# A change to a kernel

A Trainium2 kernel in Tile. Each change is traced through the code before it is run; then its result is given, and at the end why.

## The inputs

From the reference program:

~~~python
D_MODEL = 1024
BATCH = 1
SEQ = 1024
DEPTH = 2
CTX_LEN = 256
GRID_W = 64
N_MIXERS = 3
ROPE_BASE = 10000.0
EPS = 1e-6
BLOCK = 128
A_HEADS = 16
A_KV_HEADS = 4
A_GROUP = A_HEADS // A_KV_HEADS
A_HEAD_DIM = D_MODEL // A_HEADS
A_WIDTH = A_HEADS * A_HEAD_DIM
A_KV_WIDTH = A_KV_HEADS * A_HEAD_DIM
A_IN = 2 * A_WIDTH + 2 * A_KV_WIDTH
WINDOW = 128
B_HEADS = 16
B_NOPE = 64
B_ROPE = 32
B_V = 64
B_Q_LORA = D_MODEL // 2
B_KV_LORA = D_MODEL // 4
B_WIDTH = B_HEADS * B_V
B_IN = B_Q_LORA + B_KV_LORA + B_ROPE + B_WIDTH
C_INNER = 2 * D_MODEL
C_HEAD_DIM = 64
C_HEADS = C_INNER // C_HEAD_DIM
C_GROUPS = 4
C_HPG = C_HEADS // C_GROUPS
C_STATE = 128
C_CONV_K = 3
C_CHUNK = 128
C_CONV_DIM = C_INNER + 2 * C_GROUPS * C_STATE
C_IN = C_INNER + C_CONV_DIM + 2 * C_HEADS
DT_MIN = 1e-3
DT_MAX = 1e-1
kernel_name = "hybrid_interleaved_swa_mla_ssd_prefix_ctx"
F32 = jnp.float32
_drawn_inputs = setup_inputs
def setup_inputs(seed: int = 0) -> dict:
    key = jax.random.key(seed)
    ks = iter(jax.random.split(key, 40))
    def nrm(shape, scale):
        return jax.random.normal(next(ks), shape, jnp.float32) * scale
    def gain(shape):
        return 1.0 + nrm(shape, 0.05)
    D = D_MODEL
    n_a, n_b, n_c = (len(range(k, DEPTH, N_MIXERS)) for k in range(N_MIXERS))
    dt_cols = jnp.where(jnp.arange(C_IN) >= C_INNER + C_CONV_DIM, 0.1, 1.0).astype(jnp.float32)
    dt0 = jnp.exp(jax.random.uniform(next(ks), (n_c, 2, C_HEADS), jnp.float32, math.log(DT_MIN), math.log(DT_MAX)))
    a_init = jax.random.uniform(next(ks), (n_c, 2, C_HEADS), jnp.float32, 1.0, 16.0)
    return {
        "x": nrm((BATCH, SEQ, D), 1.0),
        "c": nrm((BATCH, D), 1.0),
        "ctx": nrm((BATCH, CTX_LEN, D), 1.0),
        "c_ctx": nrm((D,), 1.0),
        "ada_w": nrm((DEPTH, D, 3 * D), 0.5 * D ** -0.5),
        "ada_b": nrm((DEPTH, 3 * D), 0.02),
        "norm_g": gain((DEPTH, D)),
        "final_g": gain((D,)),
        "a_w_in": nrm((n_a, D, A_IN), D ** -0.5),
        "a_sink": nrm((n_a, A_HEADS), 1.0),
        "a_w_out": nrm((n_a, A_WIDTH, D), A_WIDTH ** -0.5),
        "b_w_in": nrm((n_b, D, B_IN), D ** -0.5),
        "b_q_norm": gain((n_b, B_Q_LORA)),
        "b_w_uq": nrm((n_b, B_Q_LORA, B_HEADS * (B_NOPE + B_ROPE)), B_Q_LORA ** -0.5),
        "b_kv_norm": gain((n_b, B_KV_LORA)),
        "b_w_ukv": nrm((n_b, B_KV_LORA, B_HEADS * (B_NOPE + B_V)), B_KV_LORA ** -0.5),
        "b_w_out": nrm((n_b, B_WIDTH, D), B_WIDTH ** -0.5),
        "c_w_in": nrm((n_c, D, C_IN), D ** -0.5) * dt_cols,
        "c_conv_w": nrm((n_c, C_CONV_K, C_CONV_DIM), C_CONV_K ** -0.5),
        "c_conv_b": nrm((n_c, C_CONV_DIM), 0.02),
        "c_dt_bias": dt0 + jnp.log(-jnp.expm1(-dt0)),
        "c_a_log": jnp.log(a_init),
        "c_d": 1.0 + nrm((n_c, C_HEADS), 0.1),
        "c_norm": gain((n_c, C_INNER)),
        "c_w_out": nrm((n_c, C_INNER, D), C_INNER ** -0.5),
    }
def setup_inputs(seed=0):
    import zlib
    import numpy as np
    out = dict(_drawn_inputs(seed))
    spreads = {}
    factors = {'ctx': 4.702,
     'ada_b': 8.0,
     'norm_g': 8.0,
     'a_sink': 8.0,
     'b_q_norm': 8.0,
     'b_w_uq': 4.357,
     'b_kv_norm': 8.0}
    for name, (base, spread) in spreads.items():
        noise = np.random.default_rng([zlib.crc32(name.encode()), seed]).standard_normal(out[name].shape)
        drawn = base * np.exp(spread * noise) if base else spread * noise
        out[name] = __import__('jax').numpy.asarray(drawn.astype(out[name].dtype))
    for name, factor in factors.items():
        out[name] = (out[name] * factor).astype(out[name].dtype)
    return out
~~~

## The kernel

This version passes the check below. Parts that the changes do not touch are left out, as marked.

~~~python
from contextlib import ExitStack
import numpy as np
import concourse.bass as bass
import concourse.tile as tile
from concourse import mybir
from concourse._compat import with_exitstack
F32 = mybir.dt.float32
F32R = mybir.dt.float32r
BF16 = mybir.dt.bfloat16
AF = mybir.ActivationFunctionType
ALU = mybir.AluOpType
AX = mybir.AxisListType
PSUM = bass.MemoryType.PSUM
DRAM = bass.MemoryType.DRAM
D = 1024
SEQ = 1024
CTX = 256
TOK = SEQ + CTX
NT = TOK // 128
NP = TOK // 256
EPS = 1e-6
KB = 256
R_KB = 152
F_KB = 52
# ... lines 25 to 27 left out
class Ring:
    def __init__(self, arena, offs_kb, words):
        self.bufs = [arena[:, int(o * KB) : int(o * KB) + words] for o in offs_kb]
        self.i = 0
    def next(self):
        b = self.bufs[self.i % len(self.bufs)]
        self.i += 1
        return b
def shp(ap, *dims):
    n = 1
    for d in dims:
        n *= d
    ap = ap[:, 0:n]
    if len(dims) == 1:
        return ap
    names = "abcdefg"[: len(dims)]
    kw = {c: d for c, d in zip(names[1:], dims[1:])}
    return ap.rearrange("p (" + " ".join(names) + ") -> p " + " ".join(names), **kw)
@with_exitstack
def kernel_body(ctx: ExitStack, tc: tile.TileContext, t, out, dbg=None):
    nc = tc.nc
    dbg = dbg or {}
    cpool = ctx.enter_context(tc.tile_pool(name="cpool", bufs=1))
    dpool = ctx.enter_context(tc.tile_pool(name="dpool", bufs=1, space=DRAM))
    ppool = ctx.enter_context(tc.tile_pool(name="ppool", bufs=1, space=PSUM))
    PB = ppool.tile([128, 8, 512], F32, name="PB")
    R = cpool.tile([128, R_KB * KB], F32R, name="arena_r")
    F = cpool.tile([128, F_KB * KB], F32, name="arena_f")
    ident = cpool.tile([128, 128], F32, name="ident")
    small = cpool.tile([128, 512], F32, name="small")
    krF = cpool.tile([128, NT, 32], F32, name="krF")
    q0_d = dpool.tile([4, 2, 2, 64, NT, 2, 128], F32, name="q0_d")
    g0_d = dpool.tile([8, 128, TOK], F32, name="g0_d")
    x1_d = dpool.tile([TOK, D], F32, name="x1_d")
    qn_d = dpool.tile([8, 128, 2, SEQ], F32, name="qn_d")
    qr_d = dpool.tile([4, 128, 2, SEQ], F32, name="qr_d")
    g1_d = dpool.tile([8, 128, SEQ], F32, name="g1_d")
    og_d = dpool.tile([8, 128, SEQ], F32, name="og_d")
    gate_d = dpool.tile([2, 2, D], F32, name="gate_d")
    load = nc.sync.dma_start
    load2 = nc.scalar.dma_start
    def r_at(kb, *dims):
        n = int(np.prod(dims))
        return shp(R[:, int(kb * KB) : int(kb * KB) + n], *dims)
    def f_at(kb, *dims):
        n = int(np.prod(dims))
        return shp(F[:, int(kb * KB) : int(kb * KB) + n], *dims)
    _so = [0]
    def sm(n):
        o = _so[0]
        _so[0] += n
        assert _so[0] <= 512
        return small[:, o : o + n]
    class Banks:
        def __init__(self, *banks):
            self.banks = banks
            self.i = 0
        def __call__(self):
            b = self.banks[self.i % len(self.banks)]
            self.i += 1
            if isinstance(b, int):
                return PB[:, b, :]
            return PB[:, b[0] : b[0] + 2, :].rearrange("p a b -> p (a b)")
    pss = Banks(0, 1, 2, 3, 4, 5)
    pst = Banks(6, 7)
    def split(hi, lo, src, lo_eng=None):
        nc.scalar.copy(hi, src)
        (lo_eng or nc.vector).tensor_sub(lo, src, hi.bitcast(F32))
    def mm3(o, a, b, first, last):
        (ah, al), (bh, bl) = a, b
        nc.tensor.matmul(o, ah, bh, start=first, stop=False)
        nc.tensor.matmul(o, al, bh, start=False, stop=False)
        nc.tensor.matmul(o, ah, bl, start=False, stop=last)
    cc = sm(16)
    load(out=cc, in_=t["cc"])
# ... lines 103 to 109 left out
    const = sm(2)
# ... lines 111 to 116 left out
        load2(out=ident, in_=t["ident"])
        load2(out=adab, in_=t["adab_col"].rearrange("p (l j) -> p l j", l=2))
        load2(out=ng, in_=t["norm_g_col"].rearrange("p (l j) -> p l j", l=2))
        load2(out=nsink, in_=t["a_sink"].partition_broadcast(128))
# ... lines 121 to 136 left out
        load(out=x, in_=src)
# ... lines 138 to 154 left out
    def build_h(p, xt, hT, A, B, fast=False, ks=range(8)):
        w = 1 if p == 0 else 0
        for k in ks:
            nc.vector.tensor_scalar(xt[:, k, :], xt[:, k, :], A[:, k, w : w + 1], B[:, k, w : w + 1], ALU.mult, ALU.add)
            if k % 2:
                hi = hT[:, 0, k - 1 : k + 1, :]
                nc.scalar.copy(hi, xt[:, k - 1 : k + 1, :])
                eng = nc.vector if fast or k % 4 == 1 else nc.gpsimd
# ... lines 163 to 173 left out
    sm_ring8 = SmallRing(6, 8)
    def load_w(dst, src, stage, nk, n, lo_eng=None, col0=0, k0=0):
# ... lines 176 to 200 left out
    ev = Ring(F, [38, 40, 42, 44, 46], 512)
# ... lines 202 to 217 left out
        for _, fn in todo:
            fn()
    def fetch(bi):
        wt[bi] = r_at(wst[bi % 2], 2, 8, 256)
        src = w_in[:, blocks[bi] : blocks[bi] + 256].rearrange("(k p) n -> p k n", p=128)
        got = []
        def get(i):
            got.append(shp(stg.next(), 2, 256))
            load(out=got[i], in_=src[:, 2 * i : 2 * i + 2, :])
        def cut(i):
            ks = slice(2 * i, 2 * i + 2)
            split(wt[bi][:, 0, ks, :], wt[bi][:, 1, ks, :], got[i], nc.gpsimd)
        def second():
            cut(0)
            get(3)
            cut(1)
            cut(2)
        for i in range(3):
            get(i)
        later(1, second)
        later(2, lambda: cut(3))
    ada0 = AdaLN(0)
    ada1 = AdaLN(1)
    def ada_vec():
        stage = Ring(F, [14, 16, 18, 20], 512)
        acc = Ring(F, [22, 24, 26, 28], 512)
# ... lines 244 to 280 left out
        ps = pss()
# ... lines 282 to 309 left out
    def proj_t(bi, gp, c):
        W, c0 = wt[bi], blocks[bi]
        ps = PB[:, 4, :] if (bi, gp) == (9, 0) else pss()
# ... lines 313 to 379 left out
    rbr = Ring(F, [42, 47], 256)
# ... lines 381 to 391 left out
    psv = Banks(5)
    def load_wo(Wo, src, ring, engs):
        i = 0
        for k in range(8):
            for c in range(2):
                st = ring.next()
                load(out=st, in_=src[k * 128 : k * 128 + 128, c * 512 : c * 512 + 512])
                cs = slice(c * 512, c * 512 + 512)
                split(Wo[k][:, 0, cs], Wo[k][:, 1, cs], st, engs[i % len(engs)])
                i += 1
    ORDER = (2, 0, 3, 1, 4, 5, 6, 7, 8, 9)
    class UnitA:
# ... lines 404 to 423 left out
        def prep(self):
            ti, g = self.ti, self.g
            self.gt = shp(gr.next(), 2, 128)
            load(out=self.gt, in_=g0_d[2 * g : 2 * g + 2, :, ti * 128 : ti * 128 + 128].rearrange("c p n -> p c n"))
            self.mx, self.nm, self.den, self.esk = sm_ring(), sm_ring(), sm_ring(), sm_ring()
        def score(self, h):
            g, qT = self.g, self.qT
# ... lines 431 to 435 left out
            parts = [(nl, 256, 0, 0)]
            if nl:
                parts.append((0, nl, self.k0 * 128, (self.k0 - (self.ti - 1)) * 128))
            mx = None
            nm = self.nm[:, h : h + 1]
            for i, (po, n, ko, mo) in enumerate(parts):
                S = pss3()[:, 0:n]
# ... lines 443 to 445 left out
                mx = nm if i == len(parts) - 1 else self.mx[:, h : h + 1]
# ... lines 447 to 457 left out
        def post2(self):
            den = self.den
# ... lines 460 to 463 left out
        def T(self, ci):
            pt = shp(pst3(), 4, 128)
# ... lines 466 to 470 left out
        def PV(self, ci):
            if ci == 0:
                self.pv = psv()
            PT = self.PT.pop(ci)
            for s in range(2):
                nc.tensor.matmul(
                    self.pv, V[:, self.chunks[ci], self.g, :], PT[:, s],
                    start=ci == 0 and s == 0, stop=ci == self.m - 1 and s == 1,
                )
        def fin(self, og):
            self.og = og
            pvv = self.pv.rearrange("p (j e q) -> p j e q", j=2, e=2)
            o, o2 = shp(or1.next(), 2, 128), shp(or2.next(), 2, 128)
            for e, a, b in ((0, 0, 64), (1, 64, 0)):
                nc.scalar.copy(o[a : a + 64], pvv[b : b + 64, :, e, :])
                nc.scalar.copy(o2[a : a + 64], pvv[a : a + 64, :, e, :])
            self.o, self.o2 = o, o2
        def fin2(self, fast=False):
            g, og = self.g, self.og
            o, o2 = self.o, self.o2
            rt = shp(pst3(), 4, 128)
            for j in range(2):
                nc.tensor.transpose(rt[:, j, :], self.rb[:, j * 128 : j * 128 + 128], ident)
            rs = shp(rtr.next(), 2, 128)
            eng = nc.vector if fast else nc.gpsimd
            eng.tensor_add(o, o, o2)
            nc.vector.tensor_mul(rs, rt[:, 0:2, :], self.gt)
            eng.tensor_mul(o, o, rs)
            hi = og[:, 0, 2 * g : 2 * g + 2, :]
            eng.tensor_copy(hi, o)
            eng.tensor_sub(og[:, 1, 2 * g : 2 * g + 2, :], o, hi.bitcast(F32))
    def outproj(ti, og, last=False):
        x = xr0.next()
        load(out=x, in_=src0(ti))
        gate = gx if ti >= 2 else gc
        cs = [slice(c * 512, c * 512 + 512) for c in range(2)]
# ... lines 507 to 509 left out
        ps = [None, None]
        for c, ka, kb in order:
# ... lines 512 to 521 left out
        load(out=x1_d[ti * 128 : ti * 128 + 128, :], in_=x)
    units = [UnitA(ti, g) for ti in ORDER for g in range(4)]
    def wo_load():
# ... lines 525 to 527 left out
        for i in range(len(pieces) + 3):
            if i < len(pieces):
                k, cs = pieces[i]
# ... lines 531 to 533 left out
            if i >= 3:
                k, cs, st = staged.pop(0)
# ... lines 536 to 541 left out
    wo_fill = wo_load()
# ... lines 543 to 546 left out
        for _ in range(n):
# ... lines 548 to 555 left out
    parts = [(p, b) for h in range(2) for p in range(2) for b in (2 * h, 2 * h + 1)]
# ... lines 557 to 559 left out
    def ada_load(h, k):
        aw[h, k] = shp(awr.next(), 2, 512)
        src = t["ada_w"][0, k * 128 : k * 128 + 128, 0 : 2 * D].rearrange("p (a c) -> p a c", a=2)
        load(out=aw[h, k], in_=src[:, :, h * 512 : h * 512 + 512])
# ... lines 564 to 575 left out
        load(out=xn[i][0], in_=src0(i))
# ... lines 577 to 581 left out
    def scale(i, eng):
# ... lines 583 to 585 left out
        else:
            eng.tensor_scalar_mul(x, x, st[:, 2:3])
    def bank(g):
        return shp(PB[:, g % 4, :], 2, 256)
    def turn(g):
        p, b = parts[g]
        for kk in range(2):
            for j in range(2):
                c0 = (2 * b + kk) * 128
                nc.tensor.transpose(
                    bank(g)[:, kk, j * 128 : j * 128 + 128], xn[2 * p + j][0][:, c0 : c0 + 128], ident
                )
    def h_part(g):
        p, b = parts[g]
        w = 1 if p == 0 else 0
        hs[g] = shp(hr.next(), 2, 256)
        for kk in range(2):
            k = 2 * b + kk
            sa, sb = ada0.A[:, k, w : w + 1], ada0.B[:, k, w : w + 1]
            nc.vector.tensor_scalar(hs[g][:, kk], bank(g)[:, kk], sa, sb, ALU.mult, ALU.add)
        nc.scalar.copy(hT[p][:, 0, 2 * b : 2 * b + 2, :], hs[g])
    def h_low(g, eng):
        p, b = parts[g]
        ks = slice(2 * b, 2 * b + 2)
        eng.tensor_sub(hT[p][:, 1, ks, :], hs[g], hT[p][:, 0, ks, :].bitcast(F32))
    def v_part(g):
        p, b = parts[g]
        h, W = hT[p], wt[0]
        for j in range(2):
            js = slice(j * 128, j * 128 + 128)
            o = PB[:, 4 + p % 2, j * 256 : j * 256 + 256]
            for k in (2 * b, 2 * b + 1):
                mm3(o, [h[:, s, k, js] for s in range(2)], [W[:, s, k, :] for s in range(2)], k == j == 0, j == 1 and k == 7)
        if b == 3:
            o = PB[:, 4 + p % 2, :].rearrange("p (j h d) -> p j h d", j=2, h=4)
            vs = V[:, 2 * p : 2 * p + 2]
            for j in range(2):
                nc.scalar.copy(vs[:, j, :, 0:64], o[:, j])
            for j in range(2):
                nc.vector.tensor_sub(vs[:, j, :, 64:128], o[:, j], vs[:, j, :, 0:64].bitcast(F32))
    wt[0] = r_at(wst[0], 2, 8, 256)
    def w0_load(i):
        w0[i] = shp(w0r.next(), 2, 256)
        load(out=w0[i], in_=w_in[256 * i : 256 * i + 256, 1280:1536].rearrange("(k p) n -> p k n", p=128))
    def w0_cut(i):
        ks = slice(2 * i, 2 * i + 2)
        split(wt[0][:, 0, ks, :], wt[0][:, 1, ks, :], w0[i], nc.vector if i % 2 else nc.gpsimd)
# ... lines 633 to 653 left out
    for i in range(2):
        scale(i, nc.vector)
# ... lines 656 to 673 left out
    scale(2, nc.vector)
    h_part(1)
    scale(3, nc.vector)
# ... lines 677 to 705 left out
    for g in range(4, NG + 2):
# ... lines 707 to 711 left out
        if g == 5:
            scale(4, nc.vector)
            scale(5, nc.vector)
        if g in (7, 11):
            norm(g - 1 if g < 8 else 8)
        if g in (8, 12):
            norm(7 if g < 10 else 9)
            scale(6 if g < 10 else 8, nc.vector)
        if g in (9, 13):
            scale(7 if g < 10 else 9, nc.scalar)
# ... lines 722 to 725 left out
        if g == 7:
            next_item()
            fetch(1)
# ... lines 729 to 733 left out
        if g == 12:
            load(out=cosa, in_=t["cos_a"])
            load(out=sina, in_=t["sin_a"])
# ... lines 737 to 739 left out
    in_order = tc.manual_schedule()
    in_order.__enter__()
    for bi, gp, c in order:
        next_item()
        if bi + 1 < 10 and bi + 1 not in started:
            started.add(bi + 1)
            fetch(bi + 1)
        steps(ada_steps, 1 if gp and blocks[bi] < 1536 else 2)
        if (bi, gp, c) == (9, 2, 0):
            load2(out=mask, in_=t["mask"])
            load2(out=gx, in_=gate_d[0, 0, :].partition_broadcast(128))
            load2(out=gc, in_=gate_d[0, 1, :].partition_broadcast(128))
        if (bi, gp) == (8, 0):
            units[0].prep_q()
            units[0].prep()
            units[1].prep_q()
        if (bi, gp) == (9, 0):
            units[1].prep()
            units[2].prep_q()
            for h in range(4):
                units[0].score(h)
        r = proj_t(bi, gp, c)
# ... lines 762 to 764 left out
        if bi >= 8 and gp != 1:
            for _ in range(2):
                next(wo_fill, None)
    while due:
        next_item()
    in_order.__exit__(None, None, None)
    units[1].score(0)
    units[1].score(1)
    tq = iter([(u, c) for u in units for c in range(u.m)])
# ... lines 774 to 777 left out
    for _ in range(2):
        next_T()
    filler = iter(())
    og = None
    fins = []
    for ui, u in enumerate(units):
        if ui in (1, 2):
            next(wo_fill, None)
            next(wo_fill, None)
        if u.g == 0:
            og = shp(ogr.next(), 2, 8, 128)
            steps = 4 * u.m - 2
            done = 0
        nu = units[ui + 1] if ui + 1 < len(units) else None
        nnu = units[ui + 2] if ui + 2 < len(units) else None
        at = {}
        for h in range(2, 4):
            at.setdefault(min(h - 2, max(0, u.m - 3)), []).append(h)
        for ci in range(u.m):
            if nu:
                for h in at.get(ci, ()):
                    nu.score(h)
            if ci == 0:
                while fins:
                    fins.pop()()
                if nnu:
                    nnu.prep()
                if ui + 3 < len(units):
                    units[ui + 3].prep_q()
# ... lines 807 to 811 left out
            u.PV(ci)
# ... lines 813 to 816 left out
            if nnu:
                for h, at0 in enumerate((max(0, u.m - 3), u.m - 1)):
                    if ci == at0:
                        nnu.score(h)
# ... lines 821 to 823 left out
        u.fin(og)
        fins.append(u.fin2)
        if u.g == 3:
            for _ in filler:
                pass
            filler = outproj(u.ti, og, last=nu is None)
    units[-1].fin2(fast=True)
    last_outproj = filler
    pst = Banks(6, 7)
    hT1 = [r_at(o, 2, 8, 256) for o in (134, 80, 0, 16, 32)]
    wst1 = [96, 48, 96, 96, 48, 96, 48, 96, 48, 96]
    ckvT = r_at(114, 2, 2, TOK)
    cqT = [r_at(64, 4, SEQ), r_at(134, 4, SEQ)]
    cosb = f_at(0, 8, 32)
    sinb = f_at(1, 8, 32)
    qn = f_at(8, 512)
    kvn = f_at(10, 256)
    junk = f_at(34.5, 512).bitcast(BF16)
    stg = Ring(F, [30, 32.25, 49.5], 576)
    xr = Ring(F, [22, 26, 45], 1024)
    xtr = Ring(F, [14, 37], 2048)
    ev = Ring(F, [2, 4, 6, 12], 512)
    ukK = r_at(134, 2, 2, 1024)
    ukV = r_at(64, 2, 2, 1024)
    def src1(i):
        return x1_d[i * 128 : i * 128 + 128, :]
# ... lines 850 to 854 left out
    def fetch1(bi, eng=None):
        kind, c0, n = blocks1[bi]
        nk = 4 if kind[0] == "q" else 8
        wt1[bi] = r_at(wst1[bi], 2, nk, n)
        load_w(wt1[bi], t["b_w_uq"] if kind[0] == "q" else w_in1, stg, nk, n, lo_eng=eng, col0=c0)
    def rstd(ps, n, st):
        nc.scalar.activation(junk[:, 0:n], ps, AF.Square, accum_out=st[:, 0:1])
        nc.gpsimd.tensor_scalar(st[:, 1:2], st[:, 0:1], 1.0 / n, EPS, ALU.mult, ALU.add)
# ... lines 863 to 866 left out
    build_h(0, xts.pop(0), hT1[0], ada1.A, ada1.B, fast=True)
    xts[1] = build_x(1, src1, xr, xtr, junk)
    build_h(1, xts.pop(1), hT1[1], ada1.A, ada1.B, fast=True)
    load2(out=cosb, in_=t["cos_b"].rearrange("p (t d) -> p t d", t=8))
    load2(out=sinb, in_=t["sin_b"].rearrange("p (t d) -> p t d", t=8))
    for _ in last_outproj:
        pass
    load2(out=qn, in_=t["b_q_norm"].partition_broadcast(128))
    nc.vector.tensor_scalar_mul(qn, qn, B_SCALE)
    load2(out=kvn, in_=t["b_kv_norm"].partition_broadcast(128))
    fetch1(1)
    pend = []
    def flush(n=0):
        while len(pend) > n:
            pend.pop(0)()
    def kv_tile(ti):
        p, j = ti // 2, ti % 2
        W = wt1[0]
        ps = pss()
        for k in range(8):
            mm3(
# ... lines 888 to 893 left out
        e = ev.next()
        nc.vector.scalar_tensor_tensor(e[:, 0:256], ps[:, 0:256], r, kvn, ALU.mult, ALU.mult)
        kr = krF[:, ti : ti + 1, :]
# ... lines 897 to 903 left out
        def rest():
            pt = pst()
            for c in range(2):
                nc.tensor.transpose(pt[:, c * 128 : c * 128 + 128], e[:, c * 128 : c * 128 + 128], ident)
            ts = slice(ti * 128, ti * 128 + 128)
            split(ckvT[:, 0, :, ts], ckvT[:, 1, :, ts], shp(pt[:, 0:256], 2, 128))
        pend.append(rest)
    wcq = R[:, 48 * KB : 144 * KB].rearrange("p (c n) -> p c n", c=2)[:, :, 0 : 16 * KB]
    wcq = wcq.rearrange("p c (s k n) -> p c s k n", s=2, k=8)
    def cq_tile(ti):
        p, j = (ti + 2) // 2, ti % 2
        ps = pss()
        for c in range(2) if ti == 0 else (slice(0, 2),):
            o = ps[:, c * 256 : c * 256 + 256] if ti == 0 else shp(ps, 2, 256)
            for k in range(8):
                mm3(
# ... lines 920 to 925 left out
        e = ev.next()
        nc.vector.scalar_tensor_tensor(e, ps, r, qn, ALU.mult, ALU.mult)
        def rest():
            pt = shp(pst(), 4, 128)
            for c in range(4):
                nc.tensor.transpose(pt[:, c, :], e[:, c * 128 : c * 128 + 128], ident)
            ts = slice(ti * 128, ti * 128 + 128)
            split(cqT[0][:, :, ts], cqT[1][:, :, ts], pt)
        pend.append(rest)
    swap1 = [i ^ 8 for i in range(32)]
    def qr_tile(c, half):
        W = wt1[3]
        ts = slice(half * 512, half * 512 + 512)
        ps = pss()
        for k in range(4):
            mm3(
                ps, [W[:, s, k, c * 128 : c * 128 + 128] for s in range(2)], [cqT[s][:, k, ts] for s in range(2)],
                k == 0, k == 3,
            )
        a, r = ev.next(), ev.next()
        nc.vector.tensor_mul(a, ps, cosq[:, ts])
        nc.vector.stream_shuffle(out=r, in_=ps, mask=swap1)
        nc.gpsimd.tensor_mul(r, r, sinq[:, ts])
        nc.gpsimd.tensor_add(a, a, r)
        def rest():
            q = shp(qst.next(), 2, 512)
            split(q[:, 0].bitcast(F32R), q[:, 1].bitcast(F32R), a)
            load(out=qr_d[c, :, :, ts], in_=q)
        pend.append(rest)
    def qn_tile(bi, pair, half):
        W = wt1[bi]
        c = pair % 4
        ts = slice(half * 512, half * 512 + 512)
        ps = pss()
        for k in range(4):
            mm3(
                ps, [W[:, s, k, c * 128 : c * 128 + 128] for s in range(2)], [cqT[s][:, k, ts] for s in range(2)],
# ... lines 963 to 965 left out
        split(q[:, 0].bitcast(F32R), q[:, 1].bitcast(F32R), ps)
        load(out=qn_d[pair, :, :, ts], in_=q)
    gpairs = [(2, 3), (4, 1)]
    gview = [
        R[:, o * KB : (o + 2 * d) * KB].rearrange("p (q n) -> p q n", q=2)[:, :, 0 : 16 * KB].rearrange(
# ... lines 971 to 974 left out
    def g_tile(bi, gp, c, ps=None):
        c0 = blocks1[bi][1]
        W = wt1[bi]
        ps = pss() if ps is None else ps
        for k in range(8):
            mm3(
                shp(ps, 2, 256),
                [W[:, s, k, c * 128 : c * 128 + 128] for s in range(2)],
                [gview[gp][:, :, s, k, :] for s in range(2)],
                k == 0, k == 7,
            )
            if k in (2, 5):
                yield
        gg = ev.next()
        nc.scalar.activation(gg, ps, AF.Silu)
        ch = (c0 - 800) // 128 + c
        if gp == 0:
            load(out=g1_d[ch, :, 256:768], in_=gg)
        else:
            load(out=g1_d[ch, :, 768:1024], in_=gg[:, 0:256])
            load(out=g1_d[ch, :, 0:256], in_=gg[:, 256:512])
        yield
    def g_whole(bi, gp, c):
        for _ in g_tile(bi, gp, c):
            pass
    nx = norm_x(src1(4), xr, junk)
    for ti in range(NT):
        n = ti + 3
        if 4 <= n < NT:
# ... lines 1004 to 1006 left out
            if n + 1 < NT:
# ... lines 1008 to 1013 left out
    cosq = f_at(14, SEQ)
    sinq = f_at(18, SEQ)
    load2(out=cosq, in_=t["cos_q"])
    load2(out=sinq, in_=t["sin_q"])
    for ti in range(8):
        cq_tile(ti)
        flush(2)
    fetch1(3, nc.vector)
    fetch1(4)
    qst = Ring(F, [22, 26, 37, 41, 45], 1024)
    for half in range(2):
        for c in range(4):
            qr_tile(c, half)
            flush(1)
    fetch1(5)
    for bi in (4, 5):
        for i in range(8):
            qn_tile(bi, 4 * (bi - 4) + i // 2, i % 2)
            flush(max(0, 1 - i))
        fetch1(bi + 2)
    for k in range(2):
        for c in range(4):
            st = stg.next()[:, 0:512]
            load(out=st, in_=t["b_w_ukv"][k * 128 : k * 128 + 128, c * 512 : c * 512 + 512])
            dst = ukK if c < 2 else ukV
            cs = slice((c % 2) * 512, (c % 2) * 512 + 512)
            split(dst[:, 0, k, cs], dst[:, 1, k, cs], st, nc.gpsimd)
    for bi in (6, 7):
        for gp in range(2):
# ... lines 1043 to 1080 stand in the diff
                    mm3(
                        ps[:, j * 256 : j * 256 + 256],
                        [ckvT[:, s, k, ti * 128 : ti * 128 + 128] for s in range(2)],
                        [ukV[:, s, k, quad * 256 : quad * 256 + 256] for s in range(2)],
                        k == 0, k == 1,
                    )
# ... lines 1087 to 1094 stand in the diff
                    [ukK[:, s, k, pair * 128 : pair * 128 + 128] for s in range(2)],
# ... lines 1096 to 1207 stand in the diff
            if i < len(pieces):
                k, cs = pieces[i]
                st = ring.next()
                load(out=st, in_=t["b_w_out"][k * 128 : k * 128 + 128, cs])
                staged.append((k, cs, st))
            if i >= 2:
# ... lines 1214 to 1275 stand in the diff
                    if ti == 7 and c + i < 2:
                        nc.vector.tensor_mul(x[:, cs], x[:, cs], fg[:, cs])
# ... lines 1278 to 1284 stand in the diff
                nc.gpsimd.tensor_add(st[:, 2:3], st[:, 0:1], st[:, 1:2])
                nc.gpsimd.tensor_scalar(st[:, 2:3], st[:, 2:3], 1.0 / D, EPS, ALU.mult, ALU.add)
            nc.gpsimd.tensor_tensor(r, st[:, 2:3], mhalf, ALU.pow)
            if ti == 7:
                nc.vector.tensor_scalar_mul(x[:, 0:512], x[:, 0:512], r)
                load(out=out[ts, 0:512], in_=x[:, 0:512])
                nc.scalar.activation(x[:, 512:768], x[:, 512:768], AF.Copy, scale=r)
                cs = slice(768, 1024)
                nc.vector.scalar_tensor_tensor(x[:, cs], x[:, cs], r, fg[:, cs], ALU.mult, ALU.mult)
                load(out=out[ts, 512:1024], in_=x[:, 512:1024])
                continue
            for c in range(2):
                cs = css[c]
# ... lines 1298 to 1390 stand in the diff
    nf = dim // 4
    inv = (f(10000.0) ** (-np.arange(nf, dtype=f) / f(nf))).astype(f)
    row = np.repeat(np.arange(SEQ // 64), 64).astype(f)
    col = (np.arange(SEQ) % 64).astype(f)
    ar = row[:, None] * inv
    ac = col[:, None] * inv
    ang = np.concatenate([ar, ar, ac, ac], axis=-1)
    sign = np.concatenate([-np.ones(nf, f), np.ones(nf, f)] * 2)
    return np.cos(ang).astype(f), (np.sin(ang) * sign).astype(f)
def _arrays(a):
    g = lambda n: np.ascontiguousarray(np.asarray(a[n]))
    cos_a, sin_a = _rope_tables(64)
    cos_b, sin_b = _rope_tables(32)
    qi = np.arange(128)[:, None]
    kj = np.arange(384)[None, :]
    mask = np.where(np.abs(kj - 128 - qi) <= 128, 0.0, NEG).astype(np.float32)
    tab = lambda v: v.reshape(8, 128, -1).transpose(1, 0, 2).reshape(128, -1)
    cc = np.stack([g("c")[0], g("c_ctx")], -1).reshape(8, 128, 2).transpose(1, 0, 2).reshape(128, 16)
    ukv = g("b_w_ukv")[0].reshape(256, 16, 2, 64).transpose(0, 2, 1, 3).reshape(256, 2048)
    uq = g("b_w_uq")[0].reshape(512, 16, 96)
    uq = np.concatenate([uq[:, :, :64].reshape(512, 1024), uq[:, :, 64:].reshape(512, 512)], axis=1)
    r = {
        "x": g("x")[0],
        "ctx": g("ctx")[0],
# ... lines 1415 to 1419 left out
        "final_g": g("final_g"),
# ... lines 1421 to 1436 left out
        "ident": np.eye(128, dtype=np.float32),
    }
    return {k: np.ascontiguousarray(v) for k, v in r.items()}
def kernel(**inputs):
    import concourse.bacc as bacc
    from concourse.bass_utils import run_bass_kernel_spmd
# ... lines 1443 to 1452 left out
~~~

## The check

Each version is built for the chip and then run in the instruction-level simulator with its race detector on. The run must end, and the outputs must be finite and agree with the reference within bounds. A version can fail by a data race, a semaphore race, a deadlock, NaN or inf, wrong values, a read of memory that it has not written, or a refusal by the build. The simulator fills memory that was never written with NaN and refuses most reads of bytes that still belong to an earlier tile. Tile gives a tile its slot at its first write; tiles of one tag take their slots in the order in which the code first writes them, while other ready work may be reordered; a deadlock over slots is found when the kernel is built.

## Change 1, to the kernel above

~~~diff
--- before.py
+++ after.py
@@ -1043,38 +1043,42 @@
             for c in range(2):
                 g_whole(bi, gp, c)
         fetch1(bi + 2)
-    NU = 32
+    NU = 16
     Vq = f_at(34, NT, 4, 64)
-    kTb = [r_at(o, 2, TOK) for o in (0, 16, 26)]
-    qtr = Ring(R, [10, 36, 40], 1024)
-    Er = Ring(F, [10 + 2 * c for c in range(NT)], 512)
-    accr = Ring(F, [30, 32], 512)
-    glr = Ring(R, [60, 62], 512)
-    otr = Ring(F, [0, 4], 1024)
-    rbr = Ring(F, [8, 9], 256)
-    mxr = Ring(F, [44, 44.5], 128)
+    kTb = [r_at(o, 2, TOK) for o in (0, 10)]
+    KR = r_at(20, 2, TOK)
+    qbufs = [r_at(o, 4, 512) for o in (10, 32, 40)]
+    Er = Ring(F, [10 + 4 * c for c in range(6)], 1024)
+    accr = Ring(F, [44, 48], 1024)
+    glr = Ring(R, [30, 112], 512)
+    otr = Ring(F, [0, 2], 512)
     KEYB = ((0, 512), (512, 512), (1024, 256))
-    psm = PB[:, 0:3, :].rearrange("p a b -> p (a b)")
-    pst4 = Banks(3, 4, 5)
-    psv = Banks(6)
-    psx = Banks(7)
-    def make_kr(bufs):
+    PIECES = [[(0, 0)], [(0, 1)], [(1, 0)], [(1, 1)], [(0, 2), (1, 2)]]
+    PIECES += [[(b + 2, i) for b, i in p] for p in PIECES]
+    flat = krF.rearrange("p a b -> p (a b)")
+    mxr = [flat[:, 128 * i : 128 * i + 128] for i in range(2)]
+    mxpr = [shp(flat[:, 256 + 24 * i : 280 + 24 * i], 2, 4, 3) for i in range(2)]
+    ones = sm(64)
+    nc.vector.memset(ones, 1.0)
+    fillb = Banks(0, 1, 7)
+    HALF = [slice(64 * e, 64 * e + 64) for e in range(2)]
+    repr_ = Ring(F, [10, 12, 14], 512)
+    def make_kr():
         for c0, cn in ((0, 4), (4, 4), (8, 2)):
-            pt = psx()
+            pt = pst()
+            rep = shp(repr_.next(), 4, 128)
+            src = krF[:, c0 : c0 + cn].unsqueeze(2).to_broadcast([128, cn, 4, 32])
+            nc.gpsimd.tensor_copy(rep[:, 0:cn].rearrange("p c (r d) -> p c r d", r=4), src)
             for c in range(cn):
-                nc.tensor.transpose(pt[0:32, c * 128 : c * 128 + 128], krF[:, c0 + c, :], ident)
-            for i in bufs:
-                kt = kTb[i]
-                ts = slice(c0 * 128, (c0 + cn) * 128)
-                split(kt[64:96, 0, ts], kt[64:96, 1, ts], pt[0:32, 0 : cn * 128])
-        for i in bufs:
-            for s in range(2):
-                nc.gpsimd.tensor_copy(kTb[i][96:100, s, :], const[96:100, s : s + 1].to_broadcast([4, TOK]))
-    def zero_q(i):
-        nc.gpsimd.tensor_copy(shp(qtr.bufs[i], 2, 512)[96:100, 1, :], const[96:100, 1:2].to_broadcast([4, 512]))
+                nc.tensor.transpose(pt[:, c * 128 : c * 128 + 128], rep[:, c], ident)
+            ts = slice(c0 * 128, (c0 + cn) * 128)
+            split(KR[:, 0, ts], KR[:, 1, ts], pt[:, 0 : cn * 128])
+        for e in range(2):
+            r = slice(64 * e + 32, 64 * e + 36)
+            nc.gpsimd.tensor_copy(KR[r, 1, :], const[r, 0:1].to_broadcast([4, TOK]))
     def make_V(quad):
         for tp in range(NP):
-            ps = pst4()
+            ps = fillb()
             for j in range(2):
                 ti = 2 * tp + j
                 for k in range(2):
@@ -1087,8 +1091,9 @@
             nc.scalar.copy(Vq[:, 2 * tp : 2 * tp + 2], shp(ps, 2, 4, 64))
             yield
     def make_K(pair):
+        kt = kTb[pair % 2]
         for n0, n in KEYB:
-            ps = pst4()
+            ps = fillb()
             for k in range(2):
                 mm3(
                     ps[:, 0:n],
@@ -1096,112 +1101,104 @@
                     [ckvT[:, s, k, n0 : n0 + n] for s in range(2)],
                     k == 0, k == 1,
                 )
-            for e in range(2):
-                kt = kTb[(2 * pair + e) % 3]
-                split(kt[0:64, 0, n0 : n0 + n], kt[0:64, 1, n0 : n0 + n], ps[64 * e : 64 * e + 64, 0:n])
+            split(kt[:, 0, n0 : n0 + n], kt[:, 1, n0 : n0 + n], ps[:, 0:n])
             yield
-    WoB = [r_at(o, 2, 1024) for o in (44, 52, 80, 88, 96, 104, 64, 72)]
+    WoB = [r_at(o, 2, 1024) for o in (48, 56, 80, 88, 96, 104, 64, 72)]
     class UnitB:
         def __init__(self, i):
-            self.i = i
-            self.pair, self.e, self.half = i // 4, i // 2 % 2, i % 2
-            self.h = 2 * self.pair + self.e
+            self.i, self.pair, self.half = i, i // 2, i % 2
+            self.ts = slice(self.half * 512, self.half * 512 + 512)
+            self.kt = kTb[self.pair % 2]
+            self.q = qbufs[0 if i == 0 else 1 + (i - 1) % 2]
+            self.mx, self.mxp = mxr[i % 2], mxpr[i % 2]
+            self.acc = accr.next()
             self.E = {}
         def prep(self):
-            q = shp(qtr.next(), 2, 512)
-            ts = slice(self.half * 512, self.half * 512 + 512)
-            e, r = 64 * self.e, 32 * (self.h % 4)
-            load(out=q[0:64].bitcast(F32), in_=qn_d[self.pair, e : e + 64, :, ts])
-            load(out=q[64:96].bitcast(F32), in_=qr_d[self.h // 4, r : r + 32, :, ts])
-            self.qT = q
-            self.mx = mxr.next()
-        def top(self, b):
-            kt = kTb[self.h % 3]
-            for n0, n in KEYB:
-                nc.tensor.matmul(
-                    psm[:, n0 : n0 + n], self.qT[0:96, 0, b * 128 : b * 128 + 128], kt[0:96, 0, n0 : n0 + n],
-                    start=True, stop=True,
-                )
-            nc.vector.reduce_max(self.mx[:, 96 + b : 97 + b], psm[:, 0:TOK], AX.X, negate=True)
+            q = self.q.bitcast(F32)
+            load(out=q[:, 0:2], in_=qn_d[self.pair, :, :, self.ts])
+            for e in range(2):
+                r = 32 * ((2 * self.pair + e) % 4)
+                src = qr_d[self.pair // 2, r : r + 32, :, self.ts]
+                load(out=q[64 * e : 64 * e + 32, 2:4], in_=src[:, 0:1].to_broadcast([32, 2, 512]))
+                load(out=q[64 * e + 32 : 64 * e + 64, 2], in_=src[:, 1])
+        def top(self, piece, bank=0):
+            regions = []
+            for j, (b, i) in enumerate(piece):
+                n0, n = KEYB[i]
+                regions.append((b, n0, n, 256 * j))
+            for b, n0, n, o in regions:
+                bs = slice(b * 128, b * 128 + 128)
+                for s, k in ((0, self.kt), (2, KR)):
+                    for e, r in enumerate(HALF):
+                        nc.tensor.matmul(
+                            PB[:, bank + e, o : o + n], self.q[r, s, bs], k[r, 0, n0 : n0 + n], start=s == 0, stop=s == 2
+                        )
+            (b, i), n = piece[0], regions[0][2]
+            src = PB[:, bank : bank + 2, 0 : n * len(piece)]
+            if len(piece) == 1:
+                nc.vector.reduce_max(self.mxp[:, :, b, i], src, AX.X)
+            else:
+                nc.vector.reduce_max(self.mxp[:, :, b : b + 2, i], src.rearrange("p e (b n) -> p e b n", b=2), AX.X)
         def shift(self):
-            pm = psx()[:, 0:128]
+            nc.vector.reduce_max(shp(self.mx, 2, 64)[:, :, 32:36], self.mxp, AX.X, negate=True)
+            pm = PB[:, 7, 0:128]
             nc.tensor.transpose(pm[0:100], self.mx[:, 0:100], ident)
+            r = slice(32, 36)
+            nc.vector.tensor_tensor(
+                shp(self.q[r, 3], 4, 128), pm[r].unsqueeze(1).to_broadcast([4, 4, 128]),
+                ident[r, r].unsqueeze(2).to_broadcast([4, 4, 128]), ALU.mult,
+            )
+            r = slice(96, 100)
             for b in range(4):
-                o = self.qT[96:100, 0, b * 128 : b * 128 + 128]
-                nc.scalar.activation(o, pm[96:100], AF.Copy, scale=ident[96:100, 96 + b : 97 + b])
+                o = self.q[r, 3, b * 128 : b * 128 + 128]
+                nc.scalar.activation(o, pm[r], AF.Copy, scale=ident[r, 96 + b : 97 + b])
         def score(self, c):
-            kt = kTb[self.h % 3]
-            S = pst4()
+            q, kt = self.q, self.kt
             cs = slice(c * 128, c * 128 + 128)
-            mm3(S, [kt[0:100, s, cs] for s in range(2)], [self.qT[0:100, s] for s in range(2)], True, True)
-            E = Er.next()
-            nc.scalar.activation(E, S, AF.Exp)
-            self.E[c] = E
+            b = 2 + 2 * (c % 2)
+            for i, (k, s, sq, n) in enumerate(((kt, 0, 0, 64), (kt, 0, 1, 64), (kt, 1, 0, 64), (KR, 0, 2, 64), (KR, 1, 3, 36))):
+                for e in range(2):
+                    r = slice(64 * e, 64 * e + n)
+                    nc.tensor.matmul(PB[:, b + e, :], k[r, s, cs], q[r, sq], start=i == 0, stop=i == 4)
+            E = self.E[c] = shp(Er.next(), 2, 512)
+            nc.scalar.activation(E, PB[:, b : b + 2, :], AF.Exp)
+            acc = shp(self.acc, 2, 512)
             if c == 1:
-                self.acc = accr.next()
-                nc.gpsimd.tensor_add(self.acc, self.E[0], E)
+                nc.gpsimd.tensor_add(acc, self.E[0], E)
             elif c:
-                eng = nc.vector if self.i == NU - 1 and c > 5 else nc.gpsimd
-                eng.tensor_add(self.acc, self.acc, E)
-        def PV(self):
-            self.pv = psv()
-            for c in range(NT):
-                p = 64 * (c % 2)
-                nc.tensor.matmul(
-                    self.pv[p : p + 64], Vq[:, c, self.h % 4, :], self.E.pop(c), start=c < 2, stop=c >= NT - 2
-                )
+                nc.gpsimd.tensor_add(acc, acc, E)
+        def PV(self, c0, c1):
+            for c in range(c0, c1):
+                E = self.E.pop(c)
+                for e, r in enumerate(HALF):
+                    h = (2 * self.pair + e) % 4
+                    nc.tensor.matmul(PB[r, 6, :], Vq[:, c, h, :], E[:, e], start=c == 0, stop=c == NT - 1)
         def fin(self):
-            if self.e == 0 and self.half == 0:
-                UnitB.o = shp(otr.next(), 2, 512)
-                UnitB.dens = {}
-            if self.e == 0:
-                UnitB.dens[self.half] = shp(sm_ring8(), 2, 4)
-            self.den = UnitB.dens[self.half]
-            self.o = UnitB.o[:, self.half, :]
-            pv = self.pv
-            a, b2 = (slice(0, 64), slice(64, 128)) if self.e == 0 else (slice(64, 128), slice(0, 64))
-            nc.scalar.copy(self.o[a], pv[b2])
-            nc.vector.tensor_add(self.o[a], pv[a], self.o[a])
-            if self.e == 1:
-                self.gt = glr.next()
-                load(
-                    out=self.gt.bitcast(F32), in_=g1_d[self.pair, :, self.half * 512 : self.half * 512 + 512]
-                )
+            self.o = otr.next()
+            nc.scalar.copy(self.o, PB[:, 6, :])
+            self.gt = glr.next()
+            load(out=self.gt.bitcast(F32), in_=g1_d[self.pair, :, self.ts])
         def fin2(self):
-            pd = shp(psx(), 4, 128)
-            for b in range(4):
-                nc.tensor.transpose(pd[:, b, :], self.acc[:, b * 128 : b * 128 + 128], ident)
-            nc.vector.reduce_sum(self.den[:, self.e, :], pd, AX.X)
-            if self.e == 0:
-                return
-            nc.vector.reciprocal(self.den, self.den)
-            rec = self.den.rearrange("p e b -> p b e").unsqueeze(3)
-            self.rbs = []
-            for b in range(0, 4, 2):
-                rb = shp(rbr.next(), 2, 2, 64)
-                nc.scalar.copy(rb, rec[:, b : b + 2].to_broadcast([128, 2, 2, 64]))
-                self.rbs.append(rb)
-        def fin3(self):
-            if self.e == 0:
-                return
-            rt = psx()
-            for b in range(4):
-                rb = self.rbs[b // 2][:, b % 2].rearrange("p e d -> p (e d)")
-                nc.tensor.transpose(rt[:, b * 128 : b * 128 + 128], rb, ident)
-            nc.vector.tensor_mul(self.o, self.o, rt)
-            eng = nc.vector if self.i == NU - 1 else nc.gpsimd
-            eng.tensor_mul(self.o, self.o, self.gt.bitcast(F32))
-            load(out=og_d[self.pair, :, self.half * 512 : self.half * 512 + 512], in_=self.o)
-    gx1 = f_at(0, 1024)
-    fg = f_at(45, 1024)
+            acc = shp(self.acc, 2, 512)
+            for e, r in enumerate(HALF):
+                nc.tensor.matmul(PB[r, 7, :], ones, acc[:, e], start=True, stop=True)
+        def fin3(self, j):
+            js = slice(256 * j, 256 * j + 256)
+            nc.vector.reciprocal(PB[:, 7, js], PB[:, 7, js])
+            nc.vector.tensor_mul(self.o[:, js], self.o[:, js], PB[:, 7, js])
+            if j:
+                nc.vector.tensor_mul(self.o, self.o, self.gt.bitcast(F32))
+                load(out=og_d[self.pair, :, self.ts], in_=self.o)
+    gx1 = R[:, 0:1024].bitcast(F32)
+    fg = f_at(4, 1024)
     ogl = Ring(R, [114, 118], 1024)
     xr1 = Ring(R, [122, 126, 130], 1024)
-    yr = Ring(F, [10, 14, 18], 1024)
-    junk1 = f_at(44, 256).bitcast(BF16)
-    ogr1 = Ring(R, [16, 26], 2048)
-    pso1 = Banks(0, 1, 2)
+    yr = Ring(F, [26, 10, 14], 1024)
+    junk1 = f_at(8, 256).bitcast(BF16)
+    ogr1 = Ring(R, [134, 142], 2048)
+    pso1 = Banks(0, 1, 2, 3)
     def wo_pieces():
-        ring = Ring(F, [45, 47, 49], 512)
+        ring = Ring(F, [4, 6, 8], 512)
         pieces = [(k, slice(c * 512, c * 512 + 512)) for k in range(8) for c in range(2)]
         staged = []
         for i in range(len(pieces) + 2):
@@ -1214,62 +1211,35 @@
                 k, cs, st = staged.pop(0)
                 split(WoB[k][:, 0, cs], WoB[k][:, 1, cs], st)
                 yield
-    def out_tiles():
-        load2(out=gx1, in_=gate_d[1, 0, :].partition_broadcast(128))
-        load2(out=fg, in_=t["final_g"].partition_broadcast(128))
-        def fetch(ti, n=8):
-            o = shp(ogl.next(), 8, 128)
-            load(out=o[:, 0:n].bitcast(F32), in_=og_d[0:n, :, ti * 128 : ti * 128 + 128].rearrange("c p n -> p c n"))
-            x = xr1.next().bitcast(F32)
-            load(out=x, in_=x1_d[256 + ti * 128 : 384 + ti * 128, :])
-            return o, x
-        nxt = fetch(0, 7)
-        yield
+    def fetch_out(ti):
+        o = shp(ogl.next(), 8, 128)
+        load(out=o.bitcast(F32), in_=og_d[:, :, ti * 128 : ti * 128 + 128].rearrange("c p n -> p c n"))
+        x = xr1.next().bitcast(F32)
+        load(out=x, in_=x1_d[256 + ti * 128 : 384 + ti * 128, :])
+        return o, x
+    def out_tiles(nxt):
         for ti in range(8):
             ts = slice(ti * 128, ti * 128 + 128)
             o, xi = nxt
             x = yr.next()
-            of = o.bitcast(F32)
             og = shp(ogr1.next(), 2, 8, 128)
-            n = 7 if ti == 0 else 8
-            split(og[:, 0, 0:n], og[:, 1, 0:n], of[:, 0:n])
+            split(og[:, 0], og[:, 1], o.bitcast(F32))
             st = sm_ring()
             css = [slice(c * 512, c * 512 + 512) for c in range(2)]
-            pss1 = [pso1() for c in range(2)]
-            def product(c, ka, kb):
-                for k in range(ka, kb):
-                    mm3(
-                        pss1[c], [og[:, s, k, :] for s in range(2)], [WoB[k][:, s, css[c]] for s in range(2)],
-                        k == 0, k == 7,
-                    )
-                    if k % 4 == 3:
-                        yield
-            if ti == 0:
-                yield from product(0, 0, 7)
-                yield
-                load(out=of[:, 7], in_=og_d[7, :, ts])
-                nxt = fetch(1)
-                yield from product(1, 0, 7)
-                yield
-                split(og[:, 0, 7], og[:, 1, 7], of[:, 7])
             for c in range(2):
-                ps = pss1[c]
-                if ti < 7 or c == 0:
-                    yield from product(c, 7 if ti == 0 else 0, 8)
-                    parts = [css[c]]
-                else:
-                    parts = [slice(512, 768), slice(768, 1024)]
-                if c == 0 and 0 < ti < 7:
-                    nxt = fetch(ti + 1)
+                parts = [css[c]] if ti < 7 or c == 0 else [slice(512, 768), slice(768, 1024)]
                 for i, cs in enumerate(parts):
-                    if len(parts) == 2:
-                        ps = pss1[1] if i == 0 else pso1()
-                        for k in range(8):
-                            mm3(
-                                ps[:, 0:256], [og[:, s, k, :] for s in range(2)], [WoB[k][:, s, cs] for s in range(2)],
-                                k == 0, k == 7,
-                            )
                     n = cs.stop - cs.start
+                    ps = pso1()
+                    for k in range(8):
+                        mm3(
+                            ps[:, 0:n], [og[:, s, k, :] for s in range(2)], [WoB[k][:, s, cs] for s in range(2)],
+                            k == 0, k == 7,
+                        )
+                        if ti == 0 and k == 3:
+                            yield
+                    if c == 0 and ti < 7 and ti != 3:
+                        nxt = fetch_out(ti + 1)
                     nc.vector.tensor_mul(x[:, cs], ps[:, 0:n], gx1[:, cs])
                     nc.vector.tensor_add(x[:, cs], x[:, cs], xi[:, cs])
                     nc.scalar.activation(junk1[:, 0:n], x[:, cs], AF.Square, accum_out=st[:, c + i : c + i + 1])
@@ -1278,7 +1248,11 @@
                     if ti == 7 and c + i == 1:
                         nc.vector.tensor_add(st[:, 0:1], st[:, 0:1], st[:, 1:2])
                         nc.vector.tensor_scalar(st[:, 0:1], st[:, 0:1], 1.0 / D, EPS, ALU.mult, ALU.add)
+                if ti == 0:
+                    yield
             r = st[:, 3:4]
+            if ti == 3:
+                nxt = fetch_out(4)
             if ti == 7:
                 nc.vector.scalar_tensor_tensor(st[:, 2:3], st[:, 2:3], 1.0 / D, st[:, 0:1], ALU.mult, ALU.add)
             else:
@@ -1298,93 +1272,72 @@
                 nc.vector.scalar_tensor_tensor(x[:, cs], x[:, cs], r, fg[:, cs], ALU.mult, ALU.mult)
                 load(out=out[ts, cs], in_=x[:, cs])
     units = [UnitB(i) for i in range(NU)]
+    ev = Ring(F, [2, 4, 6, 8], 512)
     vk = make_V(0)
-    for m in mxr.bufs:
-        nc.vector.memset(m, 0.0)
     for bi in (8, 9):
         for c in range(2):
-            if (bi, c) == (9, 1):
-                next(vk)
-                next(vk)
             g_whole(bi, 0, c)
+            next(vk)
+    make_kr()
+    for m in mxr:
+        nc.vector.memset(m, 0.0)
     next(vk)
-    make_kr((0, 1))
+    in_order = tc.manual_schedule(engines={mybir.EngineType.PE})
+    in_order.__enter__()
     for _ in make_K(0):
         pass
-    zero_q(0)
     units[0].prep()
-    gs = [g_tile(bi, 1, c, PB[:, 3 + 2 * (bi - 8) + c, :]) for bi in (8, 9) for c in range(2)]
-    for _ in gs[0]:
-        pass
-    for b in range(3):
-        units[0].top(b)
-        next(gs[1])
-    spare, qtr.bufs[1] = qtr.bufs[1], R[:, 60 * KB : 64 * KB]
-    zero_q(1)
+    gs = [g_tile(bi, 1, c, PB[:, 6 + c, :]) for bi in (8, 9) for c in range(2)]
+    for b in range(4):
+        for i in range(3):
+            units[0].top([(b, i)], 2 * i)
+        for _ in gs[b]:
+            pass
     units[1].prep()
-    units[0].top(3)
-    next(gs[2])
-    next(vk)
-    next(vk)
     units[0].shift()
-    next(gs[2])
-    units[1].top(0)
-    next(gs[2])
-    units[1].top(1)
-    next(gs[3])
-    units[1].top(2)
-    next(gs[3])
-    units[1].top(3)
-    next(gs[3])
-    qtr.bufs[1] = spare
-    zero_q(1)
-    zero_q(2)
-    make_kr((2,))
-    out_fill = out_tiles()
     wo_fill = wo_pieces()
-    kfill = vfill = iter(())
     for ui, u in enumerate(units):
         pu = units[ui - 1] if ui else None
         nu = units[ui + 1] if ui + 1 < NU else None
-        nnu = units[ui + 2] if ui + 2 < NU else None
-        if ui % 4 == 2 and u.pair < 7:
-            kfill = make_K(u.pair + 1)
-        if ui and ui % 8 == 0:
-            vfill = make_V(u.pair // 2)
+        if nu and ui:
+            nu.prep()
         for c in range(NT):
-            if nu and ui and c in (1, 4, 6):
-                nu.top({1: 1, 4: 2, 6: 3}[c])
-            if nu and c == 8:
-                nu.shift()
-            if nnu and c == 3:
-                nnu.prep()
+            if c == 5:
+                if pu:
+                    pu.fin2()
+                    pu.fin3(0)
+                    if nu is None:
+                        pu.fin3(1)
+                u.PV(0, 5)
             u.score(c)
-            if nnu and c == 9:
-                nnu.top(0)
-            if c == 9:
-                u.PV()
-                u.fin()
-            if pu and c == 3:
-                pu.fin2()
-            if pu and c == 5:
-                pu.fin3()
-            if ui % 4 == 2 and c in (1, 3, 5):
-                next(kfill, None)
-            if ui and ui % 8 == 0 and c in (1, 2, 4, 6, 7):
-                next(vfill, None)
-            if ui % 2 and 3 <= ui < 25 and c == 0 or 25 <= ui < 29 and c in (0, 5):
+            if nu:
+                nu.top(PIECES[c])
+            if 0 < ui < 12 and (c == 3 or c == 8 and ui == 6) or ui in (12, 13) and c in (3, 8):
                 next(wo_fill, None)
-            if ui == NU - 1 and c in (0, 3, 5, 6, 7, 8, 9):
-                next(out_fill, None)
-    for _ in wo_fill:
-        pass
-    u = units[-1]
-    for f in (u.fin2, u.fin3):
-        for _ in range(2):
-            next(out_fill)
-        f()
+            if nu is None and c == 0:
+                load2(out=gx1, in_=gate_d[1, 0, :].partition_broadcast(128))
+                load2(out=fg, in_=t["final_g"].partition_broadcast(128))
+        if nu is None:
+            out_fill = out_tiles(fetch_out(0))
+        if pu and nu:
+            pu.fin3(1)
+        u.PV(5, NT)
+        u.fin()
+        if nu:
+            nu.shift()
+            fill = make_K(u.pair + 1) if u.half == 0 and u.pair < 7 else iter(())
+            if ui % 4 == 3:
+                fill = make_V(ui // 4 + 1)
+            for _ in fill:
+                pass
+    next(out_fill)
+    next(out_fill)
+    units[-1].fin2()
+    units[-1].fin3(0)
+    units[-1].fin3(1)
     for _ in out_fill:
         pass
+    in_order.__exit__(None, None, None)
 _OUT = (1, SEQ, D)
 def _rope_tables(dim):
     f = np.float32
~~~

### Trace

1. Hunks in order.
 - Setup: NU 32 to 16 (one unit = pair and half, both heads). New layouts: kTb at R 0, 10; KR at R 20; qbufs at R 10, 32, 40; Er six 4 KiB buffers; accr F 44, 48; glr R 30, 112; otr F 0, 2. Maxima move into krF; `ones = sm(64)`; fillb banks 0, 1, 7; make_kr replicates rope keys four times.
 - make_V and make_K use fillb; make_K writes all 128 partitions in one split.
 - WoB 0 and 1 move to R 48 and 56.
 - UnitB: row-tiled top and score (head e on partitions 64e up), PV into bank 6, denominators by `ones` in bank 7.
 - Output: gx1 R 0, fg F 4, yr F 26, 10, 14, junk1 F 8, ogr1 R 134, 142; banks 0 to 3; fetch_out split off.
 - Driver: PE-only manual schedule, new order of calls.

2. R map in KiB. kTb is 2·1280 words = 10 KiB each: 0–10, 10–20. KR 20–30. glr 30–32 and 112–114. qbufs 8 KiB each: 10–18, 32–40, 40–48. WoB 48–112. ckvT 114–134, ukK 134–150. Among kTb, KR, glr and qbufs, the only overlap is qbufs[0] with kTb[1]. Unit 0 alone uses qbufs[0], and pair 1's make_K is issued after ui=0's loop, when unit 0's last score is issued. Unit 1 uses qbufs[1], unit 2 qbufs[2], unit 3 qbufs[1] again, loaded at the start of ui=2 after unit 1's scores. The arenas are single tiles, so overlaps are ordered by recorded accesses in code order.

3. Are hT1 views still needed? gview[0] is R 0–32, gview[1] is 32–48 and 80–96. All gp=0 tiles precede make_kr, make_K(0) and units[0].prep. The gp=1 tiles (`gs`) run before `units[1].prep()` writes 32–40. Block 8 and 9 weights at 48–64 and 96–112 are read by gs before the first wo piece at ui=1. Clean.

4. F map: otr 0–4, wo ring 4–10, Er 10–34, Vq 34–44, acc 44–52, exactly 52. repr_ 10–16 precedes Er. fg 4–8 loads at ui=15, after wo pieces end at ui=13.

5. Does WoB 6 or 7 (R 64–80) clobber ukV early? Calls: c==3 in ui 1..11 gives 11, plus ui=6 c=8 gives 12, so pieces k=0..5. The last make_V(3) is at the end of ui=11. ui 12 and 13 give four more, 16 in total, which is exactly the generator's yield count. WoB is complete.

6. Is each product complete? q slots: 0 nope hi, 1 nope lo, 2 rows 0–31 rope hi and rows 32–63 rope lo, 3 rows 0–31 rope hi and rows 32–35 the shift. KR slot 0 holds rope-key hi in every 32-row group, so `(KR, 0, 2, 64)` gives khi·qhi + khi·qlo. `(KR, 1, 3, 36)` gives klo·qhi plus the const rows times the shift. const column 0 was previously the row paired with the shift and column 1 the zero, so column 0 is the one. Its write over partitions 32–35 lies in lines left out. kt terms are hi·hi, hi·lo, lo·hi. All three rope and three nope terms are present.

7. Shift layout: `shp(self.mx, 2, 64)[:, :, 32:36]` is columns 32–35 and 96–99; the transpose puts them on those partitions. Head 0: `pm[r]` times `ident[r, r]` broadcast over queries gives a diagonal of four blocks. Head 1 uses four Copy activations with a scale column. The vector op has one PSUM and one SBUF input, both on partition 32, output on 32. Slot 3 rows 36–63 are never read because n is 36.
 krF capacity: 320 columns; mx 0–255, mxp 256–303. make_kr reads krF before `memset(m, 0.0)` in the code, and mxp's first write comes later. Are all 2·4·3 cells written? PIECES has 5 + 5 entries: (0,0),(0,1),(1,0),(1,1), the pair for i=2, then b+2. Every cell is covered; unit 0's 12 calls cover the same.

8. Accumulation bits. In the paired top piece, region 0 (columns 0–255) finishes s=0 and s=2 before region 1's start clears the bank; only bits are cleared and region 0's data stays. Score interleaves heads e, but they sit in different banks (b+e). PV: both heads start in bank 6 on partitions 0–63 and 64–127; the Trainium skill's PSUM page says the zero region is the bank times written quadrants, so neither clears the other.

9. Row tiles sharing a bank? The same page warns that TensorE writes of different row tiles to one bank may collide. Banks 0, 2, 4 only take head 0 and banks 1, 3, 5 head 1 in top and score. Full-height fill products use banks 0 and 1 only after the last top's reduce has an ordering against them, and are themselves read out before the next top. PV and `ones` differ by column tile, which is permitted.

10. Er ring, first unit: E0–E4 in buffers 0–4; at c=5 `u.PV(0, 5)` precedes score(5), which takes buffer 5; score(6) takes buffer 0, already consumed. Middle: unit 1 starts at index 10, buffer 4, holding the old E4, consumed. Last: unit 15 starts at 150, buffer 0; E5–E9 occupy 5,0,1,2,3; yr's first buffer, F 26, is buffer 4 and is free. acc: unit i rewrites its buffer at c=1, and unit i−2 was reduced at ui=i−1, c=5.

11. Bank 7 life: fin2 at c=5, fin3(0), fin3(1) after the loop, then shift, then fill. No write falls between fin2 and fin3(1). The denominator `ones`ᵀ·acc puts each head's sum on its own 64 rows, matching o. Reciprocal in place has one PSUM input, and each multiply has at most one. The gate and o rings alternate with fin3(1) before the next fin.

12. kTb and Vq reuse: make_K(2) at the end of ui=2 writes kTb[0], last used by unit 1. make_V(1) after ui=3's `PV(5, NT)`; units 4–7 are pairs 2 and 3, heads 4–7. vk is advanced 4 + 1 = 5 times for NP = 5.

13. Tail: unit 14's fin3(1) at ui=15, c=5 precedes fetch_out(0), whose tokens 0–127 lie in half 0. Two nexts finish ti=0, c=0 and fetch tile 1. Unit 15's store follows, and tile 4 (half 1) is fetched only after ti=3. gx1 overwrites kTb[0] while pair 7 reads kTb[1]. ogl, xr1 and ogr1 overwrite ckvT and ukK after the last make_K, at ui=12.

14. Operands: gpsimd touches only SBUF. The rope load repeats its source by a zero step, not its destination. `sm(64)` must keep the 512-word assertion; the total depends on left-out lines and cannot be formed. `manual_schedule(engines=...)` is likewise a builder form whose legality is not printed. With PE in code order and dependencies following code order, no cycle appears.

15. Weighing: no fault was found on printed lines. The riskiest new access is kTb[1] written over unit 0's q at R 10–18; it is closed by `self.q = qbufs[0 if i == 0 else 1 + (i - 1) % 2]` and make_K standing after the unit's loop. The residual risk is the unseen small-tile total and refusal of an operand form. A pass is expected.

Verdict before the run: it passes the check (chance of passing: 81 in 100).

### Result

The version passed the check. It also gave the right result on a Trainium2 chip.

## Why change 1 passed

A near version produced NaN or inf:

~~~text
NonfiniteError: og_d_75 has 16384 nan elements, 12.5%
~~~

From that version to this one:

~~~diff
--- before.py
+++ after.py
@@ -1275,11 +1275,11 @@
     ev = Ring(F, [2, 4, 6, 8], 512)
     vk = make_V(0)
-    make_kr()
-    for m in mxr:
-        nc.vector.memset(m, 0.0)
     for bi in (8, 9):
         for c in range(2):
             g_whole(bi, 0, c)
             next(vk)
+    make_kr()
+    for m in mxr:
+        nc.vector.memset(m, 0.0)
     next(vk)
     in_order = tc.manual_schedule(engines={mybir.EngineType.PE})
@@ -1307,9 +1307,11 @@
                     pu.fin2()
                     pu.fin3(0)
+                    if nu is None:
+                        pu.fin3(1)
                 u.PV(0, 5)
             u.score(c)
             if nu:
                 nu.top(PIECES[c])
-            if 0 < ui < 12 and (c == 3 or c == 8 and ui in (5, 8, 11)) or ui in (12, 13) and c in (3, 8):
+            if 0 < ui < 12 and (c == 3 or c == 8 and ui == 6) or ui in (12, 13) and c in (3, 8):
                 next(wo_fill, None)
             if nu is None and c == 0:
@@ -1318,5 +1320,5 @@
         if nu is None:
             out_fill = out_tiles(fetch_out(0))
-        if pu:
+        if pu and nu:
             pu.fin3(1)
         u.PV(5, NT)
~~~

It held at the tail, where `fetch_out(0)` reads `og_d[:, :, 0:128]` for all 8 pairs. Tokens 0–127 of pair 7 are stored only by unit 14's `fin3(1)`. In this version `if nu is None: pu.fin3(1)` issues that store at ui=15, c=5. `out_tiles(fetch_out(0))` is called after that loop, and `if pu and nu:` keeps the store from being issued twice.

The near version had only `if pu: pu.fin3(1)`, placed after `out_fill = out_tiles(fetch_out(0))`. Its load came first in code order, so the dependency ran from read to write and the load met unwritten bytes. The message fits: the load covers 8·128·128 = 131072 elements, and 16384 = 128·128 is one pair's share, 12.5%. It names `og_d_75` but no pair; pair 7 follows from the code.

Unit 15's half needs no such move: `units[-1].fin3(1)` stands before `out_fill` resumes, and tile 4, the first of half 1, is fetched only at `if ti == 3`.

The deciding rule comes from the code and the message: a dependency follows the order in which accesses are written, so a load written before its store gets no wait on it. The near version on a chip: not run.

The trace in hindsight. Step 13 decided it: unit 14's `fin3(1)` at c=5 before `fetch_out(0)`, and tile 4 only after ti=3; both recount correctly. Step 15 ranked kTb[1] over unit 0's q as riskiest, not this load.

Step 11 is false in "No write falls between fin2 and fin3(1)": `fin3(0)` runs `nc.vector.reciprocal(PB[:, 7, js], PB[:, 7, js])`, which writes bank 7, columns 0–255. It is harmless, since `fin3(1)` uses columns 256–511.

Steps 6 (write of `const`) and 14 (`sm(64)` total, `manual_schedule(engines=...)`) rested on left-out lines or an unprinted builder rule. The build accepting the version settles step 14's two; the right values on the chip support step 6's reading of `const`.

To carry over. When a change splits a unit's final store into a later step and prefetches the next phase's input from DRAM, check that every store to the fetched slice, the last units' above all, is written in the code before the load.
